# A change to a kernel

A Trainium2 kernel in raw Bass. Each change is traced through the code before it is run; then its result is given, and at the end why.

## The inputs

From the reference program:

~~~python
D_MODEL = 1024
BATCH = 1
SEQ = 256
DEPTH = 1
GRID_W = 64
CTX_LEN = 256
EPS = 1e-6
GROUP_DIM = 64
CONV_GROUPS = 4
CONV_W = CONV_GROUPS * GROUP_DIM
CONV_K = 3
SGU_GROUPS = 4
SGU_W = SGU_GROUPS * GROUP_DIM
CHUNK = 128
NA_HEADS = 8
NA_HEAD_DIM = GROUP_DIM
NA_W = NA_HEADS * NA_HEAD_DIM
NA_KH = 8
NA_KW = 16
MIX_W = CONV_W + SGU_W + NA_W
IN_W = 3 * CONV_W + 2 * SGU_W + 3 * NA_W
PEER_HEADS = 8
PEER_NKEYS = 128
PEER_N = PEER_NKEYS * PEER_NKEYS
PEER_DKEY = 256
PEER_TOPK = 16
TOKEN_BLOCK = 128
kernel_name = "hybrid_conv_sgu_natten_peer_dit"
_drawn_inputs = setup_inputs
def setup_inputs(seed: int = 0) -> dict:
    key = jax.random.key(seed)
    ks = jax.random.split(key, 21)
    D = D_MODEL
    def nrm(k, shape, s):
        return jax.random.normal(k, shape, jnp.float32) * s
    return {
        "x": nrm(ks[0], (BATCH, SEQ, D), 1.0),
        "c": nrm(ks[1], (BATCH, D), 1.0),
        "ctx": nrm(ks[2], (BATCH, CTX_LEN, D), 1.0),
        "c_ctx": nrm(ks[3], (D,), 1.0),
        "ada_w": nrm(ks[4], (DEPTH, D, 6 * D), 0.5 * D ** -0.5),
        "ada_b": nrm(ks[5], (DEPTH, 6 * D), 0.02),
        "norm1_g": 1.0 + nrm(ks[6], (DEPTH, D), 0.05),
        "w_in": nrm(ks[7], (DEPTH, D, IN_W), D ** -0.5),
        "conv_w": nrm(ks[8], (DEPTH, CONV_K, CONV_W), CONV_K ** -0.5),
        "sgu_w": nrm(ks[9], (DEPTH, SGU_GROUPS, CHUNK, CHUNK), CHUNK ** -0.5),
        "sgu_b": 1.0 + nrm(ks[10], (DEPTH, SGU_GROUPS, CHUNK), 0.1),
        "sgu_norm_g": 1.0 + nrm(ks[11], (DEPTH, SGU_W), 0.05),
        "na_rpb": nrm(ks[12], (DEPTH, NA_HEADS, 2 * NA_KH - 1, 2 * NA_KW - 1), 0.2),
        "out_norm_g": 1.0 + nrm(ks[13], (DEPTH, MIX_W), 0.05),
        "w_out": nrm(ks[14], (DEPTH, MIX_W, D), MIX_W ** -0.5),
        "norm2_g": 1.0 + nrm(ks[15], (DEPTH, D), 0.05),
        "peer_wq": nrm(ks[16], (DEPTH, D, PEER_HEADS * PEER_DKEY), D ** -0.5),
        "peer_subkeys": nrm(ks[17], (DEPTH, PEER_HEADS, 2, PEER_NKEYS, PEER_DKEY // 2), (PEER_DKEY // 2) ** -0.5),
        "peer_u": nrm(ks[18], (DEPTH, PEER_N, D), D ** -0.5),
        "peer_v": nrm(ks[19], (DEPTH, PEER_N, D), 0.5),
        "final_norm_g": 1.0 + nrm(ks[20], (D,), 0.05),
    }
def setup_inputs(seed=0):
    import zlib
    import numpy as np
    out = dict(_drawn_inputs(seed))
    spreads = {}
    factors = {'sgu_b': 4.66, 'sgu_norm_g': 6.662, 'na_rpb': 4.662, 'out_norm_g': 2.932, 'norm2_g': 2.743}
    for name, (base, spread) in spreads.items():
        noise = np.random.default_rng([zlib.crc32(name.encode()), seed]).standard_normal(out[name].shape)
        drawn = base * np.exp(spread * noise) if base else spread * noise
        out[name] = __import__('jax').numpy.asarray(drawn.astype(out[name].dtype))
    for name, factor in factors.items():
        out[name] = (out[name] * factor).astype(out[name].dtype)
    return out
~~~

## The kernel

This version passes the check below. Parts that the changes do not touch are left out, as marked.

~~~python
from contextlib import ExitStack
import concourse.bass as bass
from concourse import mybir
F32 = mybir.dt.float32
F32R = mybir.dt.float32r
U32 = mybir.dt.uint32
ALU = mybir.AluOpType
ACT = mybir.ActivationFunctionType
AX = mybir.AxisListType
P = 128
D = 1024
KD = D // P
T = 256
TB = T // P
CTX = 256
KEYS = T + CTX
HEADS, HD = 8, 64
CONV_T = 2
SGU_G = 4
EPS = 1e-6
PH = 8
NK = 128
TOPK = 16
LISTS = 2 * PH
BLK = 256
RING = 4
SIDE = 2
NEG = -1.0e30
LOWEST = -3.0e38
SLOTS = 8
BANKS = 4
CHUNKS = NK
GT = 4
SUB = 32
SUBS = 3
ND = T - SUB * SUBS
ND1 = ND - P
ROWS = PH // 4 * TOPK
DOTS = SUBS * ROWS
GROUPS = ND // GT
MERGE = CHUNKS - GROUPS
A_AT = 8192
SCRATCH = (24576 - A_AT) // ND
EXP_AT = 56
TURN_AT = 72
EARLY = 32
GATHER = 4
WIDE_GATHER = 8
LATE = GROUPS - 1
OUT_BANKS = ((4, 3), (5, 3), (6, 2))
assert A_AT + CHUNKS * ND <= 28672 and EXP_AT < TURN_AT < MERGE
COL_C = 0
COL_ADA_B = COL_C + 2 * KD
COL_N1 = COL_ADA_B + 6 * KD
COL_N2 = COL_N1 + KD
COL_OG = COL_N2 + KD
COL_CONV = COL_OG + KD
COLS = COL_CONV + 3 * CONV_T
SH1, SC1, G1, SH2, SC2, G2 = range(6)
W_IN_BLOCKS = 11
OWN = (("w_in", 4), ("w_in", 3))
ASIDE = ("ada", 4 * G2)
def schedule():
    steps = [("x_squares", 0)]
    behind = []
    splits = []
    def ada(b):
        steps.append(("ada", b))
        behind.append(b)
    def turn():
        if behind:
            b = behind.pop(0)
            steps.append(("spread" if b // 4 == G2 else "column", b))
    for i in range(4):
        ada(4 * SC1 + i)
        if i == 0:
            steps.append(("stat1", 0))
        if i == 1:
            steps.append(("in_part", 0))
        ada(4 * SH1 + i)
        turn()
        turn()
        if i == 0:
            steps += [("split", n) for n in range(len(OWN))]
        steps.append(("scaled_h", i))
        if i >= 2:
            steps.append(("in_part", i - 1))
    steps += [("split", len(OWN)), ("in_part", 3)]
    later = [4 * s + b for s in (G1, SH2, SC2) for b in range(4)]
    for b in (4, 3, 1, 2, 0, 5, 6, 7, 8, 9, 10):
        steps.append(("w_in", b))
        splits.append(("w_in", b))
        if b == 3:
            steps.append(("ctx_squares", 0))
        if b == 4:
            steps.append(("split", len(OWN) + 1))
        elif b != 3 and len(splits) + 1 < W_IN_BLOCKS:
            steps.append(("split", len(splits) + 1))
        turn()
        turn()
        if b == 0:
            steps.append(("gating", 0))
        if b == 9:
            steps += [("squares", 0), ("squares", 1)]
        if b in (7, 8):
            ada(later.pop(0))
        if b not in (3, 4, 10):
            ada(later.pop(0))
        if b == 2:
            steps.append(("stat1", 1))
        if b == 0:
            steps.append(("context", 0))
        if b == 9:
            steps += [("group", 0), ("group", 1)] + [("quarter", q) for q in range(4)]
# ... lines 115 to 134 left out
        if 2 <= j <= 5:
            steps.append(("yn_round", j - 2))
        if 4 <= j <= 7:
            steps.append(("yn_rest", j - 4))
        if j == 6:
            steps.append(("squares", 2))
    q0 = len(splits)
    steps += [("squares", 3), ("out_part", 2), ("yn", 2), ("group", 3), ("out_part", 3), ("yn", 3)]
    steps += [("split", q0), ("split", q0 + 1), ("split", q0 + 2), ("w_out", 0), ("stat2", 0), ("x1_turned", 0)]
    steps += [("weight_rest", q0 + 1), ("weight_rest", q0 + 2)]
    ada(4 * G2)
    ada(4 * G2 + 1)
    ada(4 * G2 + 2)
    splits += [("w_q", b) for b in range(PH)]
    for b in range(PH):
        steps.append(("w_q", b))
        turn()
        if b == 0:
            steps.append(("split", q0 + 3))
        if b == 0:
            steps += [("keys", 0), ("split", q0 + 4)]
        elif b == 1:
            steps.append(("keys", 1))
        if b == 1:
            steps.append(("late_row", 4 * G2 + 2))
        if b >= 3 and b < 6:
            steps.append(("split", q0 + b + 2))
        if b % 2 == 1 and b > 1:
            steps += [("keys", b - 1), ("keys", b)]
        if b == 3:
            steps += [("rows_turned", n) for n in range(2)]
        if b == 6:
            ada(4 * G2 + 3)
    turn()
    return steps, splits
def blocks_of(steps):
    out = []
    for kind, b in steps:
        if kind == "w_out":
            out += [("w_out", n) for n in range(4)]
        elif kind in ("ada", "w_in", "w_q"):
            out.append((kind, b))
    out = [b for b in out if b not in OWN]
    for n, b in enumerate(OWN):
        out.insert(2 + n, b)
    waiting = [("ada", 4 * G2 + 1), ("ada", 4 * G2 + 2)]
    out = [b for b in out if b not in waiting and b != ASIDE]
    out_first = out.index(("w_out", 0))
    early = out[:out_first]
    side = [("ada", 4 * s + b) for s in (G1, SH2, SC2) for b in range(4)][:10]
    first_side = early.index(side[0]) - RING + 0.5
    asked = {}
    for n, b in enumerate(early):
        mine = [m for m in early[:n] if m not in OWN and (m in side) == (b in side)]
        depth = SIDE if b in side else RING
        if b in OWN or len(mine) < depth:
            asked[b] = first_side if b in side else -1
        else:
            asked[b] = early.index(mine[-depth])
    early = sorted(early, key=lambda b: asked[b])
    out = early + out[out_first:]
    at = out.index(("w_q", RING - 1)) + 1
    out[at:at] = waiting
    out.insert(out.index(("w_q", 0)), ASIDE)
    first = out.index(("w_q", 0))
# ... lines 200 to 211 stand in the diff
        return row_pace(before_gates - 1) + n - before_gates + 1
    return None
def row_fill(n):
    return sum(row_slot(m) == row_slot(n) for m in range(n + 1))
def bank_uses(steps):
    place, used, turn = {}, [0] * 8, [0]
    def put(name, b):
        place[name] = (b, used[b])
        used[b] += 1
    def ring(name, banks=(0, 1, 2, 3)):
        put(name, banks[turn[0] % len(banks)])
        turn[0] += 1
    sections = {SC1: 4, SH1: 5, G1: 6, SH2: 7, SC2: 6}
    for kind, n in steps:
        if kind == "stat1":
            put((kind, n), 7)
        elif kind == "w_in" and n >= 7:
            if n == 10:
                turn[0] = 0
            ring((kind, n, 0))
            ring((kind, n, 1))
        elif kind == "in_part":
            if n == 0:
                for m, (matrix, b) in enumerate(OWN):
                    put((matrix, b, 0), 6 + m)
        elif (kind, n) in OWN:
            pass
        elif kind == "w_in":
            ring((kind, n, 0))
        elif kind == "column" and n // 4 in (SC1, SH1):
            put(("mod_part", n), sections[n // 4])
        elif kind == "column" and n in LAST_TWO:
            if n == LAST_TWO[0]:
                put(("mod_last", 0), 1)
        elif kind == "column":
            if n % 4 == 0:
                put(("mod", n // 4), sections[n // 4])
        elif kind == "score_pair":
            for e in range(2):
                put(("scores", 2 * n + e), (4, 2)[n % 2] + e)
        elif kind == "turned_pair":
            for e in range(2):
                put(("turned", 2 * n + e), 6 + e)
        elif kind == "attend_pair":
            if n % 2 == 0:
                put(("attend", n // 2), n // 2 % 2)
        elif kind == "group":
            put((kind, n), (2, 3, 0, 3)[n])
        elif kind == "out_part":
            if n in (0, 2):
                for m in (n, n + 1):
                    put(("w_out", m), 4 + m)
        elif kind == "w_out":
            pass
        elif kind == "stat2":
            put((kind, 0), 0)
        elif kind == "x1_turned":
            for j in range(4):
                put((kind, j), (1, 2, 3, 7)[j])
        elif kind in ("squares", "split", "late_row", "weight_rest", "context", "ctx_squares", "yn", "yn_round", "yn_rest", "quarter", "scores", "scaled_h", "x_squares"):
            pass
        elif kind == "keys":
            put((kind, n), 4 + n % 4)
        elif kind == "gating":
            put((kind, n), 4)
# ... lines 277 to 285 left out
def build(nc, x_t, ctx_t, cols, rows, sgu_gain, final_gain, constants, sgu_wt, bias_mask, ada_w, w_in,
# ... lines 287 to 301 left out
    with ExitStack() as stack:
        def sbuf(name, shape, dtype=F32):
            return stack.enter_context(nc.sbuf_tensor(name, shape, dtype))
        def sem(name):
            return stack.enter_context(nc.semaphore(name))
# ... lines 307 to 324 left out
        A = sbuf("A", [P, 32768])
        A3 = A[:, A_AT:A_AT + CHUNKS * ND].rearrange("p (c t) -> p c t", t=ND)
        at = [0]
        def part(size, start=None):
            if start is not None:
                at[0] = start
            at[0] += size
            return A[:, at[0] - size:at[0]]
# ... lines 333 to 338 left out
        cv_at = at[0]
# ... lines 340 to 350 left out
        assert at[0] <= 24576
# ... lines 352 to 375 left out
        expert = A[:, 27136:27264].bitcast(U32)
        h2_rows = A[:, 0:SUBS * D].rearrange("p (s d) -> p s d", s=SUBS)
# ... lines 378 to 388 left out
        with ExitStack() as views:
            sums = []
            for n in range(SUBS):
# ... lines 392 to 415 left out
        aside = aside_raw[:, :].rearrange("p (k n) -> p k n", k=KD)
        stage = [bias[:, j, :] for j in range(4)] + [stage2[:, j * D:(j + 1) * D] for j in range(4)]
        gathered = [A[:, a:a + D] for a in (3072, 6144, 7168)] + [last_row[:, :]]
        gathered += [A[:, a:a + D] for a in (28672, 29696, 30720, 31744)]
        g2b = sbuf("g2b", [P, D])
        gate_buf = sbuf("gate_buf", [P, 4, GT, NK])
        ONE1 = gate_buf[:, 0:2]
        ONE2 = gate_buf[:, 2:4]
        mrow = gate_buf[:, 0, :, :].rearrange("p (n a) b -> p n (a b)", n=2)
        rinv = gate_buf[:, 2, :, :].rearrange("p a b -> p (a b)")
        root = gate_buf[:, 3, :, :].rearrange("p a b -> p (a b)")
        roots = [root, gate_buf[:, 1, :, :].rearrange("p a b -> p (a b)")]
        fin = gate_buf[:, :, :, :].rearrange("p a b c -> p (a b c)")[:, 0:D]
        choice = sbuf("choice", [P, 3, TB, P])
        choice_t = sbuf("choice_t", [P, 3, ND])
        gelu_buf = choice[:, 0:2, :, :].rearrange("p n b t -> p n (b t)")[:, :, 0:ND]
        row_expert = sbuf("row_expert", [P, SUBS, ROWS], U32)
        row_gate = sbuf("row_gate", [P, SUBS, ROWS])
        row_dot = sbuf("row_dot", [P, SUBS, ROWS])
        con = sbuf("con", [P, 5 * P + 2 + SUB])
        ident, ones, group_ones, iota, row_ones = (con[:, n * P:(n + 1) * P] for n in range(5))
        row_pick = con[:, 5 * P:5 * P + 2]
        fold4 = con[:, 5 * P + 2:5 * P + 2 + SUB]
        colv = sbuf("colv", [P, COLS])
        csil = sbuf("csil", [P, KD, 32])
        exp_first = sbuf("exp_first", [P, 1])
        mod = sbuf("mod", [P, 5, KD, 2])
        gain1 = sbuf("gain1", [P, KD, 2])
        gain2 = sbuf("gain2", [P, KD])
        eps = sbuf("eps", [P, 1])
        gms = sbuf("gms", [P, 3, TB * SGU_G])
        nmax = sbuf("nmax", [P, HEADS * TB])
        psum_ = sbuf("psum_", [P, HEADS * TB])
        pinv = sbuf("pinv", [P, HEADS * TB])
        top_v = sbuf("top_v", [P, TB, 2, TOPK])
        top_i = sbuf("top_i", [P, TB, 2, TOPK], U32)
        gsum = sbuf("gsum", [P, 2, TB * PH])
        fsum = sbuf("fsum", [P, 3, TB * 2])
        consts_in, x_in, ctx_in, cols_in, gating_in, bias_in, subkeys_in, g2_row_in = map(
            sem, ("consts_in", "x_in", "ctx_in", "cols_in", "gating_in", "bias_in", "subkeys_in", "g2_row_in"))
        own_split = sem("own_split")
        aside_full = sem("aside_full")
        own_full = [sem(f"own_full{n}") for n in range(len(OWN))]
        ring_full = [[sem(f"ring{r}_full{s}") for s in range((RING, RING, SIDE)[r])] for r in range(3)]
        bank_full = [sem(f"bank_full{b}") for b in range(8)]
        bank_free = [sem(f"bank_free{b}") for b in range(8)]
        dve_done = sem("dve_done")
        weight_rounded, weight_split, h_full, h_rounded, ctx_ready = map(
            sem, ("weight_rounded", "weight_split", "h_full", "h_rounded", "ctx_ready"))
        query_split = sem("query_split")
        quarter_rounded, quarter_split, first_quarter_split = map(
            sem, ("quarter_rounded", "quarter_split", "first_quarter_split"))
        yn_rounded, yn_split = sem("yn_rounded"), sem("yn_split")
        x_summed, ctx_squared, ctx_summed = map(sem, ("x_summed", "ctx_squared", "ctx_summed"))
        silu_zero, silu_ready, sq_ready, root_ready, h_ready, mrow_ready = map(
            sem, ("silu_zero", "silu_ready", "sq_ready", "root_ready", "h_ready", "mrow_ready"))
        proj_ready, sv_ready, svroot_ready, svn_ready = map(
            sem, ("proj_ready", "sv_ready", "svroot_ready", "svn_ready"))
        nmax_ready, exp_ready, prob_ready, pt_ready = map(sem, ("nmax_ready", "exp_ready", "prob_ready", "pt_ready"))
        yr_ready, ys_ready, yroot_ready, yn_ready = map(sem, ("yr_ready", "ys_ready", "yroot_ready", "yn_ready"))
        h2_scaled = sem("h2_scaled")
        x1_ready, x1s_ready, h2_ready, h2_hi_ready, h2_split = map(
            sem, ("x1_ready", "x1s_ready", "h2_ready", "h2_hi_ready", "h2_split"))
        qp_ready, keys_ready = map(sem, ("qp_ready", "keys_ready"))
        eps_ready, gms_ready = sem("eps_ready"), sem("gms_ready")
        stage_full = [sem(f"stage_full{s}") for s in range(SLOTS)]
        u_read, v_read, a_made = map(sem, ("u_read", "v_read", "a_made"))
        expert_ready, gate_in, row_used, row_gelu = map(sem, ("expert_ready", "gate_in", "row_used", "row_gelu"))
        expert_in = [sem(f"expert_in{s}") for s in range(SUBS)]
        row_full = [sem(f"row_full{s}") for s in range(WIDE_GATHER)]
        rows_copied, rows_laid = sem("rows_copied"), sem("rows_laid")
        folded, act_out, dve_out = sem("folded"), sem("act_out"), sem("dve_out")
        ones_made, multiplied, one2_square = map(sem, ("ones_made", "multiplied", "one2_square"))
        topk_step, shifted, exped, choice_ready, scratch_free, turned, choice_t_ready = map(
            sem, ("topk_step", "shifted", "exped", "choice_ready", "scratch_free", "turned", "choice_t_ready"))
        one1_made, one2_made, gates_done, gated = map(sem, ("one1_made", "one2_made", "gates_done", "gated"))
        out_full, fsum_ready, x1s_added = map(sem, ("out_full", "fsum_ready", "x1s_added"))
        fin_in, res_ready, fsq_ready, froot_ready, out_ready, stored = map(
            sem, ("fin_in", "res_ready", "fsq_ready", "froot_ready", "out_ready", "stored"))
        block = stack.enter_context(nc.Block())
        def opened(eng, name):
            b, use = place[name]
            if use:
                eng.wait_ge(bank_free[b], use)
            return bank[b]
        def full(eng, name):
            b, use = place[name]
            eng.wait_ge(bank_full[b], use + 1)
            return bank[b]
        def fill_sem(name):
            return bank_full[place[name][0]]
        def free_sem(name):
            return bank_free[place[name][0]]
        def which(block_name):
            return [block_name in ring for ring in rings].index(True)
        def raw(block_name):
            if block_name in OWN:
                return own[:, OWN.index(block_name)]
            if block_name == ASIDE:
                return aside
            r = which(block_name)
            return (WR, WR2, side_raw)[r][:, ring_of[block_name] % (RING, RING, SIDE)[r]]
        def low(block_name):
            if block_name in OWN:
                return own_lo[:, OWN.index(block_name)]
            return (WR_lo, WR2_lo)[which(block_name)][:, ring_of[block_name] % RING]
        def landed(eng, block_name):
            if block_name in OWN:
                eng.wait_ge(own_full[OWN.index(block_name)], 16)
            elif block_name == ASIDE:
                eng.wait_ge(aside_full, 16)
            else:
                n, r = ring_of[block_name], which(block_name)
                depth = (RING, RING, SIDE)[r]
                eng.wait_ge(ring_full[r][n % depth], 16 * (n // depth + 1))
        @block.sync
        def _(sp):
            sp.dma_start(colv[:, :], cols).then_inc(cols_in, 16)
            sp.dma_start(X1, x_t).then_inc(x_in, 16)
            sp.dma_start(con[:, :], constants).then_inc(consts_in, 16)
            for n, (matrix, b) in enumerate(blocks):
                if (matrix, b) in OWN:
                    sp.dma_start(raw((matrix, b)), sources[matrix][b]).then_inc(own_full[OWN.index((matrix, b))], 16)
                elif (matrix, b) == ASIDE:
                    old = place[("w_in", W_IN_BLOCKS - 1, 1)]
                    sp.wait_ge(bank_full[old[0]], old[1] + 1)
                    sp.dma_start(aside, sources[matrix][b]).then_inc(aside_full, 16)
                else:
                    slot, r = ring_of[(matrix, b)], which((matrix, b))
                    depth = (RING, RING, SIDE)[r]
                    if slot >= depth:
                        old = place[last_read(rings[r][slot - depth])]
                        sp.wait_ge(bank_full[old[0]], old[1] + 1)
                    elif r == 1:
                        old = place[("attend", 3)]
                        sp.wait_ge(bank_full[old[0]], old[1] + 1)
                    sp.dma_start(raw((matrix, b)), sources[matrix][b]).then_inc(ring_full[r][slot % depth], 16)
# ... lines 553 to 558 left out
                if (matrix, b) == ("w_q", PH - 1):
# ... lines 560 to 568 left out
                    for s in range(SUBS):
                        if s == SUBS - 1:
                            old, use = place[("w_q", PH - 1)]
                            sp.wait_ge(bank_full[old], use + 1)
                        for q in range(4):
                            sp.dma_start(h2_rows[q * SUB:(q + 1) * SUB, s, :],
                                         turned_tokens[ND1 + s * SUB:ND1 + (s + 1) * SUB, :]).then_inc(rows_laid, 16)
# ... lines 576 to 604 left out
        def _(pe):
# ... lines 606 to 714 left out
            def gating():
# ... lines 716 to 722 left out
                for g in range(0, SGU_G, 2):
                    for tb in range(TB):
                        at = (g // 2) * T + tb * P
                        for e in range(2):
                            mm = pe.matmul(o[halves[e], at:at + P], SV[:, tb, (g + e) * HD:(g + e + 1) * HD],
# ... lines 728 to 918 left out
            for tb in range(TB):
                pe.wait_ge(bank_free[6 + tb], used[6 + tb])
                for n in range(3):
                    mm = pe.transpose(bank[6 + tb][:, n * P:(n + 1) * P], choice[:, n, tb, :], ident)
# ... lines 923 to 962 left out
            for half in range(2):
                hh = slice(half * 512, half * 512 + 512)
                for s in range(SUBS):
                    rows = slice(ND1 + s * SUB, ND1 + (s + 1) * SUB)
                    pe.matmul(bank[2 + half][rows, :], fold4, sums[s][:, hh], start=True, stop=True,
                              tile_position=(0, ND1 + s * SUB))
# ... lines 969 to 978 left out
            for half in range(2):
                for m in range(4 * half, 4 * half + 4):
                    mm = pe.matmul(bank[2 + half][0:ND1, m % 4 * P:(m % 4 + 1) * P], OT[:, m, P:ND], ident,
# ... lines 982 to 997 left out
        def _(act):
# ... lines 999 to 1038 left out
            for kind, n in steps:
# ... lines 1040 to 1139 left out
                elif kind == "keys":
                    o = full(act, (kind, n))
                    act.activation(S[:, :, 2 * n:2 * n + 2, :].rearrange("p b l n -> p b (l n)"),
                                   o[:, :].rearrange("p (b n) -> p b n", b=TB), ACT.Copy).then_inc(keys_ready, 1)
                    act.wait_ge(keys_ready, n + 1)
# ... lines 1145 to 1169 left out
            act.wait_ge(rows_laid, 16 * 4 * SUBS)
# ... lines 1171 to 1174 left out
            act.activation(choice[:, 2, :, :], choice[:, 2, :, :], ACT.Exp).then_inc(exped, 1)
# ... lines 1176 to 1228 left out
        def _(dve):
# ... lines 1230 to 1312 left out
            def choose(tb, h, beside):
# ... lines 1314 to 1319 left out
                best = [tb * PH + h + e for e in range(2)]
# ... lines 1321 to 1361 left out
            def name_experts(h):
                tb, heads, cols = TB - 1, slice((TB - 1) * PH + h, (TB - 1) * PH + h + 2), slice(h * TOPK, (h + 2) * TOPK)
# ... lines 1364 to 1375 left out
                link(dve.tensor_reduce(choice[:, 0:2, tb, cols], picked, AX.X, ALU.add))
                dve.scalar_tensor_tensor(expert[:, cols], choice[:, 0, tb, cols], float(NK), choice[:, 1, tb, cols],
                                         ALU.mult, ALU.add).then_inc(expert_ready, 1)
            def row_dots(n):
                if n == 0:
                    dve.wait_ge(rows_laid, 16 * 4 * SUBS)
                s, c = n // ROWS, n % ROWS
# ... lines 1383 to 1387 left out
            def row_sums(n):
                s, c = (n - DOTS) // ROWS, (n - DOTS) % ROWS
                slot = row_slot(n)
                g, w = gathered[slot], row_gate[:, s, c:c + 1]
# ... lines 1392 to 1399 left out
            def row(count=1):
                for _ in range(count):
                    n = rows_done[0]
                    if n < DOTS:
                        row_dots(n)
                    elif n < 2 * DOTS:
                        row_sums(n)
                    rows_done[0] += 1
            def weigh_rows():
                dve.wait_ge(row_gelu, 1)
                dve.wait_ge(gate_in, 16 * 4 * SUBS)
                link(dve.tensor_tensor(row_gate[:, :, :], row_gate[:, :, :], row_dot[:, :, :], ALU.mult))
            for kind, n in steps:
# ... lines 1413 to 1483 left out
                    norm(4)
                    norm(5)
                elif kind == "group":
                    group_reciprocal(n)
                    if n == 3:
                        norm(6)
                        norm(7)
                elif kind == "w_out":
                    for b in range(4):
                        name = ("w_out", b)
                        o = full(dve, name)
                        for m in range(2):
                            k = 2 * b + m
                            ins = dve.scalar_tensor_tensor(X1[:, k, :], o[:, m * T:(m + 1) * T], mod[:, G1, k, 0:1],
                                                           X1[:, k, :], ALU.mult, ALU.add)
                        ins.then_inc(x1_ready, 1)
                        dve.wait_ge(x1_ready, b + 1)
                        dve.sem_inc(free_sem(name), 1)
                elif kind == "stat2":
                    dve.wait_ge(root_ready, 3)
                    dve.sem_inc(free_sem(("stat2", 0)), 1)
                    link(dve.reciprocal(rinv[:, 0:T], root[:, 0:T]))
                    LAG = 3
                    full(dve, ASIDE)
                    for k in range(KD + LAG):
                        if k < KD:
                            dve.scalar_tensor_tensor(H2[:, k, :], X1[:, k, :], gain2[:, k:k + 1], rinv[:, 0:T],
                                                     ALU.mult, ALU.mult).then_inc(h2_scaled, 1)
                        if k >= LAG:
                            dve.wait_ge(h2_hi_ready, k - LAG + 1)
                            m = k - LAG
                            dve.tensor_tensor(h2_lo[:, m, :], H2[:, m, :], h2_hi[:, m, :].bitcast(F32),
                                              ALU.subtract).then_inc(h2_split, 1)
                elif kind == "quarter":
                    if n < 4:
                        quarter_rest(dve, n)
                elif kind == "yn_rest" or kind == "yn":
                    for k in (n,) if kind == "yn_rest" else (2 * n, 2 * n + 1):
                        dve.wait_ge(yn_rounded, k + 1)
                        dve.tensor_tensor(YN_lo[:, k, :], YN[:, k, :], yn_hi[:, k, :].bitcast(F32), ALU.subtract)\
                           .then_inc(yn_split, 1)
                elif kind == "keys" and n % 2 == 1 and n < PH - 1:
                    dve.wait_ge(keys_ready, n + 1)
                    choose(TB - 1, n - 1, lambda at: None)
                    name_experts(n - 1)
            dve.wait_ge(keys_ready, PH)
            iota16 = iota[:, 0:TOPK].unsqueeze(1).broadcast_to([P, PH * TOPK, TOPK])
            def shift(tb):
                heads = slice(tb * PH, (tb + 1) * PH)
                dve.tensor_tensor(choice[:, 2, tb, :].rearrange("p (h k) -> p h k", k=TOPK), all_v[:, heads, :],
                                  all_v[:, heads, 0:1].broadcast_to([P, PH, TOPK]), ALU.subtract)\
                   .then_inc(shifted, 1)
            def decode(tb, beside):
                heads = slice(tb * PH, (tb + 1) * PH)
                shift(tb)
                places = all_p[:, heads, :].rearrange("p h k -> p (h k)")
                dve.tensor_scalar(digit[:, 0, :], places, 4, None, ALU.logical_shift_right)
                link(dve.tensor_scalar(digit[:, 1, :], places, TOPK - 1, None, ALU.bitwise_and))
                for p in range(2):
                    b3 = BIG.rearrange("p (m a) -> p m a", a=TOPK)
                    beside()
                    link(dve.tensor_tensor(b3, digit[:, p, :].unsqueeze(2).broadcast_to([P, PH * TOPK, TOPK]),
                                           iota16, ALU.is_equal))
                    beside()
                    b4 = BIG.rearrange("p (h k a) -> p h k a", k=TOPK, a=TOPK)
                    link(dve.tensor_tensor(b4, b4, all_i[:, heads, p, :].unsqueeze(2)
# ... lines 1550 to 1560 stand in the diff
            dve.wait_ge(exped, 1)
            e3 = choice[:, 2, :, :].rearrange("p b (h k) -> p (b h) k", k=TOPK)
            link(dve.tensor_reduce(gsum[:, 0, :], e3, AX.X, ALU.add))
            link(dve.reciprocal(gsum[:, 1, :], gsum[:, 0, :]))
            dve.tensor_tensor(e3, e3, gsum[:, 1, :].unsqueeze(2).broadcast_to([P, TB * PH, TOPK]), ALU.mult)\
               .then_inc(choice_ready, TB)
            row(12)
            for tb in range(TB):
                dve.wait_ge(turned, tb + 1)
                tt = slice(tb * P, min((tb + 1) * P, ND))
                n = tt.stop - tt.start
                dve.tensor_scalar(choice_t[:, 0, tt], bank[6 + tb][:, 0:n], -1.0, None, ALU.mult)\
                   .then_inc(choice_t_ready, 1)
                dve.tensor_copy(choice_t[:, 1:3, tt],
                                bank[6 + tb][:, P:3 * P].rearrange("p (n t) -> p n t", n=2)[:, :, 0:n])\
                   .then_inc(choice_t_ready, 1)
            def one1(j, g):
                dve.tensor_tensor(ONE1[:, j % 2, :, :], iota.unsqueeze(1).broadcast_to([P, GT, NK]),
                                  choice_t[:, 1, g * GT:(g + 1) * GT].unsqueeze(2).broadcast_to([P, GT, NK]),
                                  ALU.is_equal).then_inc(one1_made, 1)
            def gate(j, g):
                dve.wait_ge(gates_done, g + 1)
                a = A3[:, :, bass.ds(g * GT, GT)]
                dve.tensor_tensor(a, a, bank[4 + j % 2][:, :].rearrange("p (t c) -> p c t", t=GT), ALU.mult)\
                   .then_inc(gated, 1)
            def multiply(j, n):
                dve.wait_ge(a_made, n + (MERGE + 1))
                dve.tensor_tensor(A3[:, n + MERGE, :], A3[:, n + MERGE, :], gelu_buf[:, j % 2, :], ALU.mult)\
                   .then_inc(multiplied, 1)
            dve.wait_ge(choice_t_ready, 2 * TB)
            one1(0, 0)
            one1(1, 1)
            row(DOTS - LATE - rows_done[0])
            for g in range(GROUPS):
                if g >= 2:
                    dve.wait_ge(gates_done, g - 1)
                    one1(g, g)
                if g == 1:
                    dve.wait_ge(ones_made, 2)
                    dve.wait_ge(a_made, MERGE)
                if g:
                    dve.wait_ge(multiplied, g - 1)
                    gate(g - 1, g - 1)
                    dve.wait_ge(gated, g)
                    multiply(g - 1, g - 1)
                if g:
                    row()
            dve.wait_ge(multiplied, GROUPS - 1)
            gate(GROUPS - 1, GROUPS - 1)
            dve.wait_ge(gated, GROUPS)
            multiply(GROUPS - 1, GROUPS - 1)
            row(DOTS - rows_done[0])
            weigh_rows()
            row(DOTS)
            assert rows_done[0] == 2 * DOTS
            dve.wait_ge(out_full, 2)
            dve.tensor_copy(OT[:, 3:6, :].rearrange("p m t -> p (m t)"), bank[5][:, 0:3 * ND]).then_inc(dve_out, 1)
            def residual(n):
                tb, half = n // 2, slice(n % 2 * 512, n % 2 * 512 + 512)
                tmp = A[:, 10240 + n * 512:10240 + n * 512 + 512]
                dve.wait_ge(folded, n + 1)
                link(dve.tensor_tensor(tmp, bank[n][:, :], g2b[:, half], ALU.mult))
                dve.tensor_tensor(x1n[:, tb, half], x1n[:, tb, half], tmp, ALU.add).then_inc(res_ready, 1)
            def final_sum(tb):
                dve.wait_ge(fsq_ready, 2 * tb + 2)
                dve.tensor_tensor(fsum[:, 1, tb:tb + 1], fsum[:, 0, 2 * tb:2 * tb + 1], fsum[:, 0, 2 * tb + 1:2 * tb + 2],
                                  ALU.add).then_inc(fsum_ready, 1)
            def final_norm(tb):
                dve.wait_ge(froot_ready, tb + 1)
                link(dve.reciprocal(fsum[:, 1, TB + tb:TB + tb + 1], fsum[:, 2, tb:tb + 1]))
                for half in (slice(0, 512), slice(512, D)):
                    dve.scalar_tensor_tensor(x1n[:, tb, half], x1n[:, tb, half], fsum[:, 1, TB + tb:TB + tb + 1],
                                             fin[:, half], ALU.mult, ALU.mult).then_inc(out_ready, 1)
            residual(0)
            residual(1)
            residual(2)
            final_sum(0)
            residual(3)
            dve.wait_ge(fin_in, 16)
            dve.wait_ge(res_ready, 2 * TB)
            final_norm(0)
            final_sum(1)
            final_norm(1)
        @block.gpsimd
        def _(pool):
            pool.wait_ge(ctx_squared, 1)
            for n, rows_left in enumerate((4, 2, 1)):
                if n:
                    pool.wait_ge(ctx_summed, n)
                pool.tensor_tensor(SQ[:, 0:rows_left, T:KEYS], SQ[:, 0:rows_left, T:KEYS],
                                   SQ[:, rows_left:2 * rows_left, T:KEYS], ALU.add).then_inc(ctx_summed, 1)
            for n in range(4, 16):
                quarter_rest(pool, n)
            for b in range(3):
                pool.wait_ge(x1s_ready, b + 1)
                pool.tensor_tensor(YS[:, 2 * b, :], YS[:, 2 * b, :], YS[:, 2 * b + 1, :], ALU.add).then_inc(x1s_added, 1)
            for n in range(q0 + 3, q0 + PH):
                slot = ring_of[splits[n]] % RING
                pool.wait_ge(weight_rounded, whole(n))
                pool.tensor_tensor(WR2_lo[:, slot], WR2[:, slot], weight_hi[n].bitcast(F32), ALU.subtract)\
                    .then_inc(query_split, 1)
            def gather(n):
                s, c, slot = n % DOTS // ROWS, n % ROWS, row_slot(n)
                before = [m for m in range(n) if row_slot(m) == slot]
                if before:
                    pool.wait_ge(row_used, before[-1] + 1)
                if row_pace(n):
                    pool.wait_ge(a_made, row_pace(n))
# ... lines 1669 to 1686 stand in the diff
            for n in range(EARLY, DOTS):
                if n % ROWS == 0:
                    pool.wait_ge(expert_in[n // ROWS], 16 * 4)
                gather(n)
# ... lines 1691 to 1698 stand in the diff
def bias_places():
    import numpy as np
    grid_w, kh, kw = 64, 8, 16
    q = np.arange(T)
    r, c = q // grid_w, q % grid_w
    start = np.clip(c - kw // 2, 0, grid_w - kw)
    inside = (c[None, :] >= start[:, None]) & (c[None, :] < start[:, None] + kw)
    dr = r[None, :] - r[:, None] + kh - 1
    dc = np.where(inside, c[None, :] - c[:, None] + kw - 1, 0)
    return inside, dr, dc
def kernel(**inputs):
    import numpy as np
    import concourse.bacc as bacc
    from concourse.bass_utils import run_bass_kernel_spmd
    f = {k: np.asarray(v) for k, v in inputs.items()}
    one = {k: f[k][0] for k in f if k not in ("c", "c_ctx", "final_norm_g")}
    def tiles(a):
        return np.ascontiguousarray(a.reshape(-1, P, a.shape[-1]).transpose(1, 0, 2))
    def column(a):
        return a.reshape(-1, P).T
    def in_blocks(a):
        return np.ascontiguousarray(a.reshape(KD, P, -1, BLK).transpose(2, 1, 0, 3))
    c2 = np.stack([column(f["c"][0]), column(f["c_ctx"])], axis=-1).reshape(P, 2 * KD)
    conv = one["conv_w"].reshape(3, CONV_T, P).transpose(2, 1, 0).reshape(P, 3 * CONV_T)
    cols = np.concatenate([c2, column(one["ada_b"]), column(one["norm1_g"]), column(one["norm2_g"]),
                           column(one["out_norm_g"]), conv], axis=1)
    gating_bias = one["sgu_b"].reshape(2, 2, 1, P).transpose(1, 0, 2, 3)
    rows = np.concatenate([np.broadcast_to(gating_bias, (2, 2, TB, P)).reshape(-1), one["ada_b"][G2 * D:]])[None]
    pick = np.kron(np.ones((4, 1)), np.eye(32))
    constants = np.concatenate([np.eye(P), np.ones((P, P)), np.kron(np.eye(2), np.ones((HD, HD))),
                                np.tile(np.arange(P), (P, 1)), np.tile(pick[:, 0:1], (1, P)), pick[:, 0:2],
                                np.kron(np.ones((4, 1)), np.eye(SUB))],
                               axis=1).astype(np.float32)
    inside, dr, dc = bias_places()
    bias_mask = np.full((HEADS, T, T), NEG, np.float32)
    bias_mask[:, inside] = one["na_rpb"][:, dr[inside], dc[inside]]
    bias_mask = bias_mask.reshape(HEADS, TB, P, T).transpose(2, 0, 1, 3)
    arrays = {
        "x_t": tiles(one["x"].T),
        "ctx_t": tiles(one["ctx"].T),
        "cols": cols,
        "rows": rows,
        "sgu_gain": np.broadcast_to(one["sgu_norm_g"], (P, BLK)),
        "final_gain": np.broadcast_to(f["final_norm_g"], (P, D)),
        "constants": constants,
        "sgu_wt": one["sgu_w"].transpose(2, 0, 1),
        "bias_mask": bias_mask,
        "ada_w": in_blocks(one["ada_w"]),
        "w_in": in_blocks(one["w_in"]),
        "w_out": in_blocks(one["w_out"]),
        "w_q": in_blocks(one["peer_wq"]),
        "subkeys_t": one["peer_subkeys"].transpose(3, 0, 1, 2).reshape(P, LISTS, NK),
        "peer_u_t": one["peer_u"].reshape(NK, NK, KD, P).transpose(0, 3, 2, 1).reshape(NK, P, D),
        "peer_u": one["peer_u"],
        "peer_v": one["peer_v"],
    }
    nc = bacc.Bacc("TRN2", target_bir_lowering=False, num_devices=1)
    arrays = {f"in_{k}": np.ascontiguousarray(v) for k, v in arrays.items()}
    args = [nc.dram_tensor(k, v.shape, mybir.dt.from_np(v.dtype), kind="ExternalInput").ap()
            for k, v in arrays.items()]
    result = nc.dram_tensor("out_x", (T, D), F32, kind="ExternalOutput").ap()
    build(nc, *args, result)
    r = run_bass_kernel_spmd(nc, [arrays], core_ids=[0])
    return r.results[0]["out_x"].reshape(1, T, D)
~~~

## The check

Each version is built for the chip and then run in the instruction-level simulator with its race detector on. The run must end, and the outputs must be finite and agree with the reference within bounds. A version can fail by a data race, a semaphore race, a deadlock, NaN or inf, wrong values, a read of memory that it has not written, or a refusal by the build. The simulator fills memory that was never written with NaN and refuses most reads of bytes that still belong to an earlier tile.

## Change 1, to the kernel above

~~~diff
--- before.py
+++ after.py
@@ -200,12 +200,15 @@
     second = [b for b in out[first:] if b not in waiting]
     return out, [[b for b in out if b not in second + side and b not in OWN and b != ASIDE], second, side]
 LAST_TWO = (4 * SC2 + 2, 4 * SC2 + 3)
+TWO_ROWS = ROWS // 4
+def by_row(columns):
+    return columns.rearrange("p (j q i) -> p q j i", q=4, i=TWO_ROWS)
 def row_slot(n):
     return n % GATHER if n < EARLY else (n - EARLY) % WIDE_GATHER
 def row_pace(n):
     before_gates = DOTS - LATE
     if n < EARLY:
-        return 10 + 6 * n // 5
+        return 2 + 6 * n // 5
     if n < before_gates:
         return row_pace(EARLY - 1) + (3 * (n - EARLY) + 3) // 2
     if n < before_gates + WIDE_GATHER:
@@ -1550,11 +1553,11 @@
                                            .broadcast_to([P, PH, TOPK, TOPK]), ALU.mult))
                     beside()
                     link(dve.tensor_reduce(choice[:, p, tb, :], b3, AX.X, ALU.add))
-            choose(TB - 1, PH - 2, lambda at: None)
+            choose(TB - 1, PH - 2, lambda at: row() if at > 8 - GATHER else None)
             name_experts(PH - 2)
             shift(TB - 1)
             for h in range(0, PH, 2):
-                choose(0, h, lambda at: row() if h > 0 or at > 6 else None)
+                choose(0, h, lambda at: row() if h > 0 or at > 2 else None)
             decode(0, row)
             dve.sem_inc(scratch_free, 1)
             row()
@@ -1669,18 +1672,32 @@
                 pool.indirect_dma_start(gathered[slot], None, peer_u if n < DOTS else peer_v,
                                         bass.IndirectOffsetOnAxis(ap=row_expert[:, s, c:c + 1], axis=0))\
                     .then_inc(row_full[slot], 16)
+            def experts_of_two(j):
+                pool.wait_ge(expert_ready, j + 1)
+                for q in range(4):
+                    pool.dma_start(row_expert[q * SUB:(q + 1) * SUB, 0, j * TWO_ROWS:(j + 1) * TWO_ROWS],
+                                   by_row(expert[ND1:ND1 + SUB, :])[:, q, j, :]).then_inc(expert_in[0], 16)
+            def experts_of_all(s):
+                pool.wait_ge(expert_ready, PH // 2)
+                for q in range(4):
+                    pool.dma_start(row_expert[q * SUB:(q + 1) * SUB, s, :].rearrange("p (j i) -> p j i", i=TWO_ROWS),
+                                   by_row(expert[ND1 + s * SUB:ND1 + (s + 1) * SUB, :])[:, q, :, :])\
+                        .then_inc(expert_in[s], 16)
+            experts_of_two(0)
+            experts_of_two(1)
             pool.wait_ge(a_made, 1)
             pool.memset(A3[:, MERGE:SCRATCH, :], 1.0).then_inc(ones_made, 1)
-            for q in range(4):
-                pool.wait_ge(expert_ready, q + 1)
-                for s in range(SUBS):
-                    pool.dma_start(row_expert[q * SUB:(q + 1) * SUB, s, :],
-                                   expert[ND1 + s * SUB:ND1 + (s + 1) * SUB, q * ROWS:(q + 1) * ROWS])\
-                        .then_inc(expert_in[s], 16)
             pool.wait_ge(rows_laid, 16 * 4 * SUBS)
+            pool.wait_ge(keys_ready, PH)
             for n in range(EARLY):
-                if n % ROWS == 0:
-                    pool.wait_ge(expert_in[n // ROWS], 16 * 4)
+                if n == GATHER:
+                    experts_of_two(2)
+                elif n == 2 * GATHER:
+                    experts_of_two(3)
+                elif n % TWO_ROWS == 0 and n // TWO_ROWS in (2, 3):
+                    experts_of_all(n // TWO_ROWS - 1)
+                if n % TWO_ROWS == 0:
+                    pool.wait_ge(expert_in[0], 16 * 4 * (n // TWO_ROWS + 1))
                 gather(n)
             pool.wait_ge(scratch_free, 1)
             pool.memset(A3[:, SCRATCH:CHUNKS, :], 1.0).then_inc(ones_made, 1)
@@ -1691,8 +1708,8 @@
             pool.wait_ge(choice_ready, TB)
             for s in range(SUBS):
                 for q in range(4):
-                    pool.dma_start(row_gate[q * SUB:(q + 1) * SUB, s, :],
-                                   choice[ND1 + s * SUB:ND1 + (s + 1) * SUB, 2, TB - 1, q * ROWS:(q + 1) * ROWS])\
+                    pool.dma_start(row_gate[q * SUB:(q + 1) * SUB, s, :].rearrange("p (j i) -> p j i", i=TWO_ROWS),
+                                   by_row(choice[ND1 + s * SUB:ND1 + (s + 1) * SUB, 2, TB - 1, :])[:, q, :, :])\
                         .then_inc(gate_in, 16)
             for n in range(DOTS, 2 * DOTS):
                 gather(n)
~~~

### Trace

1. Hunks in order.
 - New `TWO_ROWS = ROWS // 4` = 8 and `by_row`, a view of 128 columns as (j, q, i) with q=4 and i=8. `row_pace` for n < 32 starts at 2 instead of 10.
 - DVE: `choose(TB - 1, PH - 2, ...)` now runs `row()` for `at > 4`. `choose(0, 0, ...)` runs it for `at > 2` instead of `at > 6`.
 - Pool: the expert copies become `experts_of_two(j)` (s=0, 8 columns, `expert_in[0]`) and `experts_of_all(s)` (s=1 and 2). The old copies go, `wait_ge(keys_ready, PH)` is new, and the `expert_in[0]` waits become 64, 128, 192 and 256.
 - `row_gate` copies use the same (j, q, i) view.

2. Is the permutation consistent? Constants: ROWS=32, DOTS=96, ND=160, ND1=32. `name_experts(h)` writes columns h·16 to (h+2)·16, which is exactly j = h/2. `experts_of_two(j)` puts column j·32+q·8+i in partition group q, column j·8+i. For s=1 and 2, `experts_of_all` makes the same mapping over shapes [32,4,8]. `row_gate` takes `choice[..., 2, TB - 1, :]` through `by_row`, the same mapping. `fold4` is four stacked 32×32 identities, so it sums the four q groups whichever expert each holds. Every (token, expert) pair occurs once with its own gate, so values are unharmed.

3. Are the new DMA patterns legal? Partitions stay in dim 0 on both sides. Destination [32,8] matches source [32,8], and [32,4,8] matches [32,4,8]. No element is named twice. The dtype is U32 on both sides of the expert copies and F32 on both sides of the gate copies. Legal.

4. Are expert columns read before they are written? `experts_of_two(j)` waits `expert_ready` ≥ j+1, and DVE increments once per pair in the order h=0,2,4,6. `experts_of_all` waits for 4. For s=1 it is issued at n=16 and waited for at n=32; for s=2 it is issued at n=24 and waited for at n=64. Each of `expert_in[1]` and `expert_in[2]` gets exactly 4·16=64, and both are waited for at 64, the complete total. These two are sound.

5. Does the same hold for `expert_in[0]`? Pool's program, first trips:
 - `experts_of_two(0)`: four DMAs, possible total 64.
 - `experts_of_two(1)`: waits `expert_ready` ≥ 2 and issues four more DMAs, possible total 128.
 - waits on `a_made`, `rows_laid` and `keys_ready`, none of which concerns these DMAs.
 - n=0: `pool.wait_ge(expert_in[0], 16 * 4 * (n // TWO_ROWS + 1))`, which is 64.

 At that wait eight DMAs may be in flight on one semaphore. Each of them posts its 16 as separate engine completions. Nothing waits for the first four before the second four are issued: `expert_ready` ≥ 2 speaks only of DVE. So 64 can be made of increments from both sets.

6. Could issue on one Pool queue order them? The Trainium skill's DMA page says the opposite: 16 SDMA engines finish independently, nothing orders DMAs across them, and two DMAs in flight sharing a semaphore let the lower wait pass before the first has landed. It asks for one semaphore per in-flight slot. `gather(0)` then uses `row_expert[:, 0, 0:1]` as indices, which the j=0 DMAs write, so the bytes behind the early wait may still be stale.

7. Later trips. At n=4 `experts_of_two(2)` raises the possible total to 192. At n=8 `experts_of_two(3)` is issued before the wait for 128, so the total is up to 256 against 128. At n=16 the wait is 192 of 256. Only n=24, at 256, is complete. Three of the four waits ask for less than the possible total. The removed form had one wait for the full 64 on each semaphore.

8. Does the loop stall against DVE's new rows? At n=8 Pool needs `expert_ready` 4, which follows `choose(TB - 1, PH - 2, ...)`. Rows run inside it must be among 0 to 7. Gathers 0 to 3 need no `row_used`; gathers 4 to 7 need rows 0 to 3. The body of `choose` is left out, but if `at` runs to about 8 only some four rows run there. No stall at this point.

9. What about the rows before `scratch_free`? Gathers from n=32 come after `pool.wait_ge(scratch_free, 1)`. DVE raises it only after `decode(0, row)`, so at most 32 rows may precede. `decode` calls `beside()` three times per p, 6 rows. Suppose `at` takes 1 to 8. The old count is 2+3·8+6=32, exactly EARLY; the new one is 4+6+24+6=40. DVE's row 32 would then want a gather that Pool issues only after `scratch_free`, which is a cycle. The values of `at` stand in left-out lines; with sparse values such as 2,4,6,8 the count is 2+3+12+6=23 and there is no cycle. So this hang is likely, but not shown by printed lines.

10. Earlier gathers over live memory? Slots are A 3072, 6144, 7168 and `last_row`. The new `keys_ready` wait and the kept `rows_laid` wait precede them. Scratch of `name_experts(PH - 2)` can now overlap gathers in time; its address is left out, so this stays open. The memset of `A3[:, MERGE:SCRATCH, :]` still follows `a_made` ≥ 1.

11. Weighing. The wait for 64 on `expert_in[0]` at n=0, with 128 of increments possibly outstanding, rests on printed lines and holds on every schedule as an ordering defect. It is met before row 32. The possible cycle through `scratch_free` ranks second, and an index-read data race is the same defect seen from memory. The forecast is a semaphore race at the first `expert_in[0]` wait; a detector that took one queue's DMAs as ordered would leave the hang as the next candidate.

Verdict before the run: it fails with a semaphore race (chance of passing: 12 in 100).

### Result

The version failed with a semaphore race.

~~~text
SemaphoreRace: Pool (I-7438) waits for semaphore $196 expert_in0 >= 64, which can be met by Pool (I-7424) (incremented it to 16), Pool (I-7425) (incremented it to 32), Pool (I-7426) (incremented it to 48), Pool (I-7427) (incremented it to 64) and also by Pool (I-7429) (incremented it to 80), Pool (I-7430) (incremented it to 96), Pool (I-7431) (incremented it to 112), Pool (I-7432) (incremented it to 128): on hardware the wait may pass after either.
~~~

## Trying a fix

Steps 5 to 7 found this fault: the wait for `expert_in0` >= 64 at I-7438 can be met by I-7424 to I-7427, the copies of j=0, or by I-7429 to I-7432, those of j=1. Each pair needs its own semaphore. The likely cycle of step 9 is closed too, by a cap of EARLY rows.

~~~diff
--- before.py
+++ after.py
@@ -486,4 +486,5 @@
         expert_ready, gate_in, row_used, row_gelu = map(sem, ("expert_ready", "gate_in", "row_used", "row_gelu"))
         expert_in = [sem(f"expert_in{s}") for s in range(SUBS)]
+        pair_in = expert_in[:1] + [sem(f"pair_in{j}") for j in range(1, PH // 2)]
         row_full = [sem(f"row_full{s}") for s in range(WIDE_GATHER)]
         rows_copied, rows_laid = sem("rows_copied"), sem("rows_laid")
@@ -1554,10 +1555,13 @@
                     beside()
                     link(dve.tensor_reduce(choice[:, p, tb, :], b3, AX.X, ALU.add))
-            choose(TB - 1, PH - 2, lambda at: row() if at > 8 - GATHER else None)
+            def early_row():
+                if rows_done[0] < EARLY:
+                    row()
+            choose(TB - 1, PH - 2, lambda at: early_row() if at > 8 - GATHER else None)
             name_experts(PH - 2)
             shift(TB - 1)
             for h in range(0, PH, 2):
-                choose(0, h, lambda at: row() if h > 0 or at > 2 else None)
-            decode(0, row)
+                choose(0, h, lambda at: early_row() if h > 0 or at > 2 else None)
+            decode(0, early_row)
             dve.sem_inc(scratch_free, 1)
             row()
@@ -1677,5 +1681,5 @@
                 for q in range(4):
                     pool.dma_start(row_expert[q * SUB:(q + 1) * SUB, 0, j * TWO_ROWS:(j + 1) * TWO_ROWS],
-                                   by_row(expert[ND1:ND1 + SUB, :])[:, q, j, :]).then_inc(expert_in[0], 16)
+                                   by_row(expert[ND1:ND1 + SUB, :])[:, q, j, :]).then_inc(pair_in[j], 16)
             def experts_of_all(s):
                 pool.wait_ge(expert_ready, PH // 2)
@@ -1698,5 +1702,5 @@
                     experts_of_all(n // TWO_ROWS - 1)
                 if n % TWO_ROWS == 0:
-                    pool.wait_ge(expert_in[0], 16 * 4 * (n // TWO_ROWS + 1))
+                    pool.wait_ge(pair_in[n // TWO_ROWS], 16 * 4)
                 gather(n)
             pool.wait_ge(scratch_free, 1)
~~~

Each pair's four copies now make up the whole 64 of one semaphore, so no other copy can meet its wait. Three more semaphores come on top, which should fit. DVE can no longer want row 32 before it raises `scratch_free`. What remains open is left-out memory: gathers now start before `name_experts(PH - 2)` ends, and the memset over `expert` relies on later gathers having finished. A pass is more likely than not. Chance of passing: 66 in 100.

The patched version passed the check.

The run confirms that the four semaphores cure the race; the patched version was not run on a chip. No run tested the cap of EARLY rows alone. It guesses at the left-out values of `at`: if they are 1 to 8, it defers 8 rows past `scratch_free`, as many as the change had added before it; if they are sparse, it never acts.

## Why change 1 failed

An increment that a wait does not count, but that could also meet it, is safe only if it is ordered after the wait or after the increments that the wait counted. The second pair's increments are ordered after neither. The skill page on DMA gives the reason: the engines finish independently. Before the change all four copies of s=0 made up one full total.

A chip is exposed too: the wait does not prove that the j=0 copies have landed, and `gather(0)` could take a stale index. Because the waits on `a_made`, `rows_laid` and `keys_ready` lie between, real damage may be rare (not run).

The trace in hindsight. The forecast was right. Steps 5 and 6 decided it, and step 7's count holds: 64 of 128, 128 of 256, 192 of 256. Step 9 rests on the left-out values of `at`, and step 10 leaves the scratch address of `name_experts` open. Step 9's arithmetic holds: with `at` from 1 to 8, 4+6+24+6=40 rows precede `scratch_free` against `EARLY = 32`. No run tests this: the first ended in the race, and the patched version caps those rows at 32. The failing version with only its semaphores split was not run.

To carry over. When one batch of DMAs is split into stages that keep one semaphore with rising thresholds, check at each wait whether a later stage is already issued. If it is, and nothing orders its increments after the earlier stage's, the threshold does not prove that the earlier stage landed.
